# A change to a kernel

A Trainium2 kernel in Tile. Each change is traced through the code before it is run; then its result is given, and at the end why.

## The inputs

From the reference program:

~~~python
D_MODEL = 1024
BATCH = 1
SEQ = 512
DEPTH = 1
S5_WIDTH = D_MODEL // 2
S5_GROUP_SIZE = 16
S5_GROUPS = S5_WIDTH // S5_GROUP_SIZE
S5_STATE = 64
S5_DT_MIN = 1e-3
S5_DT_MAX = 1e-1
POOL_WIDTH = D_MODEL // 2
POOL_WINDOWS = (2, 4, 8, 16)
POOL_GROUP_SIZE = POOL_WIDTH // len(POOL_WINDOWS)
ATTN_HEADS = 16
HEAD_DIM = 64
ATTN_WIDTH = ATTN_HEADS * HEAD_DIM
ATTN_PATTERNS = ((128, 1), (512, 4), (2048, 16))
ATTN_BLOCK = 64
N_BRANCHES = 3
IN_WIDTH = S5_WIDTH + POOL_WIDTH + 3 * ATTN_WIDTH + N_BRANCHES * D_MODEL
D_FF = 4 * D_MODEL
NORM_EPS = 1e-6
NEG_INF = -1e30
kernel_name = 'hybrid_s5_pool_dilated_attn_encoder'
_drawn_inputs = setup_inputs
def setup_inputs(seed: int = 0) -> dict:
    key = jax.random.key(seed)
    ks = jax.random.split(key, 24)
    f32 = jnp.float32
    def nrm(k, shape, scale):
        return jax.random.normal(k, shape, f32) * scale
    G, N, P = S5_GROUPS, S5_STATE, S5_GROUP_SIZE
    n_idx = jnp.arange(N, dtype=f32)
    return {
        'x': nrm(ks[0], (BATCH, SEQ, D_MODEL), 1.0),
        'norm_mix': 1.0 + nrm(ks[1], (DEPTH, D_MODEL), 0.02),
        'w_in': nrm(ks[2], (DEPTH, D_MODEL, IN_WIDTH), D_MODEL ** -0.5),
        's5_lam_re': -0.5 + nrm(ks[3], (DEPTH, 2, G, N), 0.01),
        's5_lam_im': math.pi * n_idx + nrm(ks[4], (DEPTH, 2, G, N), 0.01),
        's5_log_dt': jax.random.uniform(ks[5], (DEPTH, 2, G), f32, math.log(S5_DT_MIN), math.log(S5_DT_MAX)),
        's5_b_re': nrm(ks[6], (DEPTH, 2, G, N, P), (2 * P) ** -0.5),
        's5_b_im': nrm(ks[7], (DEPTH, 2, G, N, P), (2 * P) ** -0.5),
        's5_c_re': nrm(ks[8], (DEPTH, 2, G, P, N), N ** -0.5),
        's5_c_im': nrm(ks[9], (DEPTH, 2, G, P, N), N ** -0.5),
        's5_d': nrm(ks[10], (DEPTH, S5_WIDTH), 1.0),
        's5_w_glu': nrm(ks[11], (DEPTH, S5_WIDTH, S5_WIDTH), S5_WIDTH ** -0.5),
        'pool_w': nrm(ks[12], (DEPTH, len(POOL_WINDOWS), POOL_GROUP_SIZE, POOL_GROUP_SIZE), POOL_GROUP_SIZE ** -0.5),
        'pool_scale': 1.0 + nrm(ks[13], (DEPTH, POOL_WIDTH), 0.1),
        'w_branch_s5': nrm(ks[14], (DEPTH, S5_WIDTH, D_MODEL), S5_WIDTH ** -0.5),
        'w_branch_pool': nrm(ks[15], (DEPTH, POOL_WIDTH, D_MODEL), POOL_WIDTH ** -0.5),
        'w_branch_attn': nrm(ks[16], (DEPTH, ATTN_WIDTH, D_MODEL), ATTN_WIDTH ** -0.5),
        'w_out': nrm(ks[17], (DEPTH, D_MODEL, D_MODEL), D_MODEL ** -0.5),
        'norm_mlp': 1.0 + nrm(ks[18], (DEPTH, D_MODEL), 0.02),
        'w_up': nrm(ks[19], (DEPTH, D_MODEL, D_FF), D_MODEL ** -0.5),
        'w_down': nrm(ks[20], (DEPTH, D_FF, D_MODEL), D_FF ** -0.5),
        'norm_final': 1.0 + nrm(ks[21], (D_MODEL,), 0.02),
    }
def setup_inputs(seed=0):
    import zlib
    import numpy as np
    out = dict(_drawn_inputs(seed))
    spreads = {}
    factors = {'norm_mix': 4.517,
     's5_lam_re': 8.0,
     's5_b_re': 3.334,
     's5_b_im': 3.39,
     's5_c_re': 3.368,
     's5_c_im': 3.361,
     'norm_mlp': 3.419,
     'norm_final': 2.757}
    for name, (base, spread) in spreads.items():
        noise = np.random.default_rng([zlib.crc32(name.encode()), seed]).standard_normal(out[name].shape)
        drawn = base * np.exp(spread * noise) if base else spread * noise
        out[name] = jnp.asarray(drawn.astype(out[name].dtype))
    for name, factor in factors.items():
        out[name] = (out[name] * factor).astype(out[name].dtype)
    return out
~~~

## The kernel

This version passes the check below. Parts that the changes do not touch are left out, as marked.

~~~python
from contextlib import ExitStack
import numpy as np
import concourse.bass as bass
import concourse.tile as tile
from concourse import mybir
from concourse._compat import with_exitstack
F32 = mybir.dt.float32
F32R = mybir.dt.float32r
I32 = mybir.dt.int32
AF = mybir.ActivationFunctionType
ALU = mybir.AluOpType
PSUM = bass.MemoryType.PSUM
MUL, ADD, SUB = ALU.mult, ALU.add, ALU.subtract
L = 512
D = 1024
H = 16
DFF = 4096
EPS = 1e-6
MAGIC = 12582912.0
LOG2E = 1.4426950408889634
LN2_HI = 0.693359375
LN2_LO = -2.12194440054690583e-4
TWO_PI_A = 6.28125
TWO_PI_B = 0.0019350051879882812
TWO_PI_C = 3.0199157e-07
# ... lines 26 to 33 stand in the diff
    return list(t.ap[0])
@with_exitstack
def trunk(ctx: ExitStack, tc: tile.TileContext, a: dict, out, dbg=None):
    nc = tc.nc
    VE, SE, GE, TE, SP = nc.vector, nc.scalar, nc.gpsimd, nc.tensor, nc.sync
    dbg = dbg or {}
    ctx.enter_context(tc.manual_schedule())
    def pool(name, bufs=1, **kw):
        return ctx.enter_context(tc.tile_pool(name=name, bufs=bufs, reuse_waits="tile", **kw))
    def fr(t):
        return t.bitcast(F32)
    def dump(name, t):
        if name in dbg:
            SP.dma_start(out=dbg[name], in_=t)
# ... lines 48 to 53 stand in the diff
    ps_p = pool("ps", 8, space=PSUM)
    def z(dt=F32, n=512):
        t = z_p.tile([128, 512], dt, tag="z", name="z")
        return t if n == 512 else t[:, 0:n]
    def zr():
        return z(F32R)
    def ps():
        return ps_p.tile([128, 512], F32, tag="ps", name="ps")
    def sm(n=1):
        t = small.tile([128, 4], F32, tag="sm", name="sm")
        return t[:, 0:n]
    def raw():
        return raw_p.tile([128, 1024], F32, tag="raw", name="raw")
    def copy(eng, o, i, scale=1.0):
        if eng is SE:
            SE.activation(out=o, in_=i, func=AF.Copy, scale=scale)
        elif scale != 1.0:
            eng.tensor_scalar(out=o, in0=i, scalar1=scale, scalar2=1.0, op0=MUL, op1=MUL)
        else:
            eng.tensor_copy(out=o, in_=i)
    def tt(o, i, j, op, eng=None):
        (eng or VE).tensor_tensor(out=o, in0=i, in1=j, op=op)
    def stt(o, i, s, j, op0, op1):
        VE.scalar_tensor_tensor(out=o, in0=i, scalar=s, in1=j, op0=op0, op1=op1)
    def ts(o, i, s1, s2, op0, op1, eng=None):
        (eng or VE).tensor_scalar(out=o, in0=i, scalar1=s1, scalar2=s2, op0=op0, op1=op1)
    def split(h, l, src, scale=1.0, he=None, le=None):
        copy(he or SE, h, src, scale)
        if scale != 1.0:
            stt(l, src, scale, fr(h), MUL, SUB)
        else:
            tt(l, src, fr(h), SUB, le)
    def mm3(o, wh, wl, xh, xl, first, last):
        TE.matmul(o, wh, xh, start=first, stop=False)
        TE.matmul(o, wh, xl, start=False, stop=False)
        TE.matmul(o, wl, xh, start=False, stop=last)
# ... lines 90 to 92 left out
    def later(n, f):
        clock[1] += 1
        put_off.append((clock[0] + n, clock[1], f))
    def tick():
        clock[0] += 1
        due = sorted(x for x in put_off if x[0] <= clock[0])
        if due:
            put_off[:] = [x for x in put_off if x[0] > clock[0]]
            for _, _, f in due:
                f()
        for b in background:
            if b[0] <= clock[0]:
                try:
                    b[0] = clock[0] + (next(b[1]) or 1)
                except StopIteration:
                    b[0] = None
        background[:] = [b for b in background if b[0] is not None]
    def start(gen):
        background.append([clock[0] + 1, gen])
    def finish():
        while background:
            tick()
    def run(qs):
        for q in qs:
            q()
            tick()
    pieces = []
    state = {"raw": 0, "split": 0}
    raws, splits = {}, {}
    def add_piece(src, kind="w"):
        pieces.append((src, kind))
        return len(pieces) - 1
    def raw_to(i):
        while state["raw"] <= min(i, len(pieces) - 1):
            k = state["raw"]
            src = pieces[k][0]
            A, B = src.shape[1], src.shape[2]
            r = raw()[:, 0:A * B].rearrange("p (a b) -> p a b", a=A)
            SP.dma_start(out=r, in_=src)
            raws[k] = r
            state["raw"] += 1
    def split_ops():
        i = state["split"]
        state["split"] += 1
        src, kind = pieces[i]
        A, B = src.shape[1], src.shape[2]
        box = {}
        def high():
            r = box["r"] = raws.pop(i)
            if kind == "z":
                box["h"] = [zr() for _ in range(A)]
                box["l"] = [zr() for _ in range(A)]
                for k in range(A):
                    copy(SE, box["h"][k], r[:, k])
            else:
                h = w_p.tile([128, 1024], F32R, tag="wh", name="wh")[:, 0:A * B].rearrange("p (a b) -> p a b", a=A)
                copy(SE, h, r)
                box["h3"] = h
                box["h"] = [h[:, k] for k in range(A)]
        def low():
            r = box["r"]
            if kind == "z":
                for k in range(A):
                    tt(box["l"][k], r[:, k], fr(box["h"][k]), SUB)
            else:
                l = w_p.tile([128, 1024], F32R, tag="wl", name="wl")[:, 0:A * B].rearrange("p (a b) -> p a b", a=A)
                tt(l, r, fr(box["h3"]), SUB)
                box["l"] = [l[:, k] for k in range(A)]
            splits[i] = (box["h"], box["l"])
            raw_to(i + NRAW)
        return high, low
    def split_now(n=1):
        for _ in range(n):
            for f in split_ops():
                f()
    def use(i):
        j = i + 1
        while j < len(pieces) - 1 and pieces[j][1] == "z":
            j += 1
        d = 1
        while state["split"] <= min(j, len(pieces) - 1):
            hi, lo = split_ops()
            later(d, hi)
            later(d + 1, lo)
            d += 3
        return splits[i]
    def cols(w, c0, n=128):
        return w[:, c0:c0 + n].rearrange("(k p) f -> p k f", p=128)
    def rows(w, k0, nk, c0, n=512):
# ... lines 182 to 188 stand in the diff
        if i == 1:
            P_s5.append(add_piece(cols(w_in, 384)))
        P_qk.append((add_piece(cols(w_in, C_K + 128 * i)), add_piece(cols(w_in, C_Q + 128 * i))))
    P_pool = [add_piece(cols(w_in, C_POOL + 128 * j)) for j in range(4)]
    P_c1 = [(add_piece(cols(w_in, C_G + 2048 + 128 * m)), add_piece(cols(a["w_branch_attn"], 128 * m))) for m in range(8)]
    P_c2, P_c3 = [], []
    for lst, off, w in ((P_c2, 1024, a["w_branch_pool"]), (P_c3, 0, a["w_branch_s5"])):
        for m in range(0, 8, 2):
            g = [add_piece(cols(w_in, C_G + off + 128 * (m + i))) for i in range(2)]
            lst.append((g, add_piece(cols(w, 128 * m, 256))))
    P_wo = [[], []]
    for i in range(4):
        for hf in range(2):
            P_wo[hf].append(add_piece(rows(w_out, 2 * i, 2, 512 * hf), "wz"[hf]))
    P_up, P_dn = [], []
    for g in range(4):
        P_up.append([add_piece(cols(w_up, 1024 * g + 128 * m)) for m in range(8)])
        P_dn.append([[], []])
        for x in range(8):
            i, hf = (x // 2, x % 2) if g == 3 else (x % 4, x // 4)
            P_dn[g][hf].append(add_piece(rows(w_down, 8 * g + 2 * i, 2, 512 * hf), "wz"[hf] if g == 3 else "w"))
    ident = const.tile([128, 128], F32, name="ident")
    mhalf = const.tile([128, 1], F32, name="mhalf")
    GE.memset(mhalf, -0.5)
    def gvec(name):
# ... lines 214 to 470 stand in the diff
        n = len(ks)
        def quantum(i):
            if i == 0:
                box["w"] = use(pi)
                box["p"] = ps()
            hs, ls = box["w"]
            wh, wl = hs[i], ls[i]
            if sub is not None:
                wh, wl = wh[:, sub], wl[:, sub]
            mm3(box["p"], wh, wl, hT[ks[i]], lT[ks[i]], i == 0, i == n - 1)
# ... lines 481 to 488 stand in the diff
        def f(up):
            us = z().rearrange("p (s c) -> p s c", s=8)
            copy(SE, us.rearrange("p s c -> p c s"), up.rearrange("p (c s) -> p c s", s=8))
            SP.dma_start(out=Ud[128 * j:128 * j + 128, :], in_=us.rearrange("p s c -> p (s c)"))
        return f
    def load_U(j):
        U = z().rearrange("p (g c) -> p g c", g=8)
        for s in range(8):
            SP.dma_start(
                out=U[16 * s:16 * s + 16],
                in_=ap(Ud, 128 * j * 512 + s * 64, [[512, 16], [16 * 512, 8], [1, 64]]),
            )
        return U
    for j in range(3):
        run(unit_quanta(P_s5[j], xT_h, xT_l, s5_u_done(j)))
    finish()
    PT, Bb, A8 = s5c
    prep_p.release()
    att_p = tc.alloc_tile_pool(name="att", bufs=1, side="right", reuse_waits="tile")
    qst, khh, kll, T_t = {}, {}, {}, {}
    def k_done(i):
        def f(p):
            def part_(b):
                h = 2 * i + b
                u, o = slice(64 * b, 64 * b + 64), slice(64 - 64 * b, 128 - 64 * b)
                kh, kl = khh[h], kll[h] = zr(), zr()
                copy(SE, kh[u], p[u])
                copy(SE, kh[o], p[u])
                later(1, lambda: tt(kl[u], p[u], fr(kh[u]), SUB))
                later(1, lambda: tt(kl[o], p[u], fr(kh[u]), SUB))
            part_(0)
            later(2, lambda: part_(1))
        return f
    def q_done(i):
        def f(p):
            def part_(b):
                h = 2 * i + b
                u, o = slice(64 * b, 64 * b + 64), slice(64 - 64 * b, 128 - 64 * b)
                qs = qst[h] = zr()
                copy(SE, qs[u], p[u], 0.125)
                stt(qs[o], p[u], 0.125, fr(qs[u]), MUL, SUB)
            part_(0)
            later(2, lambda: part_(1))
        return f
    def load_T(h):
        t = att_p.tile([128, 896], F32, tag="T", name="T", bufs=2)
        SP.dma_start(out=t, in_=a["ttab"][h])
        T_t[h] = t
    probs = {}
    mx, den = {}, {}
    def s_quantum(h, t):
        def f():
            if t == 0:
                mx[h], den[h] = sm(4), sm(4)
                probs[h] = []
            p = ps()
            lh = qst[h][:, t * 128:t * 128 + 128]
            TE.matmul(p, lh, khh[h], start=True, stop=False)
            TE.matmul(p, lh, kll[h], start=False, stop=True)
            s = att_p.tile([128, 512], F32, tag="S", name="S", bufs=12)
            o = 384 - 128 * t
            VE.tensor_tensor_reduce(out=s, in0=p, in1=T_t[h][:, o:o + 512], scale=1.0, scalar=-3e38,
                                    op0=ADD, op1=ALU.max, accum_out=mx[h][:, t:t + 1])
            probs[h].append(s)
            nm = sm()
            ts(nm, mx[h][:, t:t + 1], -1.0, 1.0, MUL, MUL)
            def ex():
                SE.activation(out=s, in_=s, func=AF.Exp, bias=nm, accum_out=den[h][:, t:t + 1])
            def norm():
                rd = sm(4)
                VE.reciprocal(out=rd, in_=den[h])
                for i in range(4):
                    ts(probs[h][i], probs[h][i], rd[:, i:i + 1], 1.0, MUL, MUL, GE)
            later(2, ex)
            if t == 3:
                later(4, norm)
# ... lines 565 to 568 left out
        def f():
            p = ps()
            for t in range(4):
                TE.transpose(p[:, t * 128:t * 128 + 128], probs[h][t][:, kt * 128:kt * 128 + 128], ident)
            o = z()
            copy(VE if evac_i[0] % 4 == 3 else SE, o, p)
            evac_i[0] += 1
            pts[h, kt] = o
# ... lines 577 to 580 left out
        def f():
            if kt == 0:
                avp[i] = ps()
            for b in range(2):
                h = 2 * i + b
                c = h % 8 * 64
                TE.matmul(avp[i][64 * b:64 * b + 64], vt[kt][h // 8][:, c:c + 64], pts[h, kt],
                          start=kt == 0, stop=kt == 3)
            if kt == 3:
                h, l = yT_h[i], yT_l[i] = zr(), zr()
                copy(SE, h, avp[i])
                later(1, lambda: tt(l, avp[i], fr(h), SUB))
# ... lines 593 to 595 left out
        for ri in range(2):
# ... lines 597 to 610 left out
        def f():
            p = ps()
            sp = p.rearrange("p (r g c) -> p r g c", r=2, g=4)
            for ri in range(2):
                for gp in range(4):
                    for gpar in range(2):
                        g = 2 * gp + gpar
                        TE.matmul(sp[64 * gpar:64 * gpar + 64, ri, gp], W[ri][:, 64 * g:64 * g + 64], U[:, g],
                                  start=True, stop=True)
            copy(VE, XS[:, :, :, d, 4 * j:4 * j + 4].rearrange("p c r g -> p r g c"), sp)
# ... lines 621 to 641 left out
        def f(p):
            upool.append(z())
            copy(SE, upool[g], p)
# ... lines 645 to 665 left out
        left, right = win // 2, win // 2 - 1
# ... lines 667 to 762 left out
    SP.dma_start(out=icnt, in_=ap(a["icnt"], 0, [[0, 128], [16, 4], [1, 16]]))
    psc = pl_p.tile([128, 4], F32, name="psc")
    SP.dma_start(out=psc, in_=a["pool_scale"])
    pwr = pl_p.tile([128, 4, 128], F32, name="pwr")
    SP.dma_start(out=pwr, in_=a["pool_w"].rearrange("g c d -> c g d"))
# ... lines 768 to 771 left out
    acc = {}
    def gate(pi, hTl):
        box = {}
# ... lines 775 to 779 left out
        def f(p):
            if stage == 0:
                acc[m] = z()
                stt(acc[m], box["th"], 1.0, p, ADD, MUL)
                return
            t = box["th"]
            stt(t, t, 1.0, p, ADD, MUL)
            if stage == 1:
                tt(acc[m], acc[m], t, ADD, GE)
            else:
                tt(acc[m], acc[m], t, ADD)
                h, l = mT_h[m], mT_l[m] = zr(), zr()
                def fin():
                    copy(SE, h, acc[m], 0.5)
                    later(1, lambda: stt(l, acc[m], 0.5, fr(h), MUL, SUB))
                later(1, fin)
# ... lines 796 to 886 left out
    SP.dma_start(out=dgs, in_=a["s5_dq"])
    SP.dma_start(out=i16, in_=a["ident16"])
    Y2, Y_h, Y_l = {}, {}, {}
    def s5_yT(b):
        for gpar in range(2):
            YT[2 * b + gpar] = z()
        for th in range(2):
            p = ps()
            tp = p.rearrange("p (t a c) -> p t a c", t=4, a=2)
# ... lines 896 to 901 left out
        xs = (2 * b, 2 * b + 1)
        ts_ = {x: z() for x in xs}
# ... lines 904 to 935 left out
    def glu(x):
# ... lines 937 to 941 left out
        def fin():
# ... lines 943 to 945 left out
            ys_h[x], ys_l[x] = zr(), zr()
            later(1, lambda: split(ys_h[x], ys_l[x], t, 0.25))
        later(1, fin)
    vq = {}
    def s5_script():
        yield from s5_V(0)
        vq[0][0]()
        yield 5
        yield from s5_V(1)
# ... lines 955 to 957 left out
        yield from s5_V(2)
# ... lines 959 to 962 left out
        yield from s5_V(3)
# ... lines 964 to 970 left out
        yield from s5_yT(1)
# ... lines 972 to 975 left out
    for m in range(8):
# ... lines 977 to 980 left out
        box, qs = gate(P_c1[m][0], None)
        run(qs)
        run(unit_quanta(P_c1[m][1], yT_h, yT_l, branch_done(box, m, 0)))
    for stage, P, yh, yl in ((1, P_c2, ypool_h, ypool_l), (2, P_c3, ys_h, ys_l)):
        for n, (gs, b) in enumerate(P):
            boxes = []
            for pi in gs:
                box, qs = gate(pi, None)
                boxes.append(box)
# ... lines 990 to 992 left out
            for i, m in enumerate((2 * n, 2 * n + 1)):
                run(unit_quanta(b, yh, yl, branch_done(boxes[i], m, stage), ks=range(4), sub=slice(128 * i, 128 * i + 128)))
    pl_p.release()
    right1.release()
    h_p = tc.alloc_tile_pool(name="h", bufs=1, side="right", reuse_waits="tile")
    h_t = [h_p.tile([128, 1024], F32, name=f"h{t}") for t in range(4)]
    for t in range(4):
        SP.dma_start(out=h_t[t], in_=a["x"][t * 128:t * 128 + 128, :])
    g_mlp = gvec("norm_mlp")
    def add_h(t, hf, p):
        o = h_t[t][:, 512 * hf:512 * hf + 512]
        tt(o, p, o, ADD)
    for _ in range(4):
        tick()
    mh = [mT_h[m] for m in range(8)]
    ml = [mT_l[m] for m in range(8)]
    def add_all(hf, acc):
# ... lines 1010 to 1017 stand in the diff
        for k in range(8):
            hs, ls = splits[P[k // 2]]
            mm3(p, lh[k][:, o], ll[k][:, o], hs[k % 2], ls[k % 2], k == 0, k == 7)
            tick()
            if k == 6 and mid:
                mid()
        return p
    hn_t = {}
# ... lines 1026 to 1043 stand in the diff
        hn_t[t] = hn_tile()
        first_squares(t, hn_t[t])
        add_h(t, 1, p)
        norm_rows(t, g_mlp, hn_t[t])
    g_fin = gvec("norm_final")
    def relu2(p, aT_h, aT_l):
        r, h, l = z(), zr(), zr()
        aT_h.append(h)
        aT_l.append(l)
        SE.activation(out=r, in_=p, func=AF.Relu)
        later(1, lambda: tt(r, r, r, MUL))
        later(2, lambda: copy(SE, h, r))
        later(3, lambda: tt(l, r, fr(h), SUB))
    for g in range(4):
        aT_h, aT_l = [], []
        m0 = 0
        if g == 0:
            us = []
            for half in range(2):
                o = slice(256 * half, 256 * half + 256)
                for m in range(2):
                    if half == 0:
                        us.append((splits[P_up[0][0]] if m == 0 else use(P_up[0][1]), ps()))
                    (hs, ls), p = us[m]
                    for k in range(8):
                        mm3(p[:, o], hs[k], ls[k], hT_h[k][:, o], hT_l[k][:, o], k == 0, k == 7)
# ... lines 1070 to 1076 stand in the diff
        for m in range(m0, 8):
            run(unit_quanta(P_up[g][m], hT_h, hT_l, lambda p: relu2(p, aT_h, aT_l)))
        add_all(0, tokmajor(P_dn[g][0], aT_h, aT_l))
        if g < 3:
            add_all(1, tokmajor(P_dn[g][1], aT_h, aT_l))
    for t in range(4):
        p = tok_inner(P_dn[3][1], aT_h, aT_l, t)
        o = hn_tile()
        first_squares(t, o)
        add_h(t, 1, p)
        norm_rows(t, g_fin, o)
        SP.dma_start(out=out[t * 128:t * 128 + 128, :], in_=o)
    h_p.release()
def _layout(inp):
# ... lines 1091 to 1098 stand in the diff
    perm = lambda w: f(w.reshape(2, 8, 2, 16, -1).transpose(0, 2, 1, 3, 4).reshape(512, -1))
    d["w_branch_s5"] = perm(inp["w_branch_s5"][0])
    wg = perm(inp["s5_w_glu"][0])
    d["w_glu"] = f(perm(f(wg.T)).T)
    d["pool_scale"] = f(inp["pool_scale"][0].reshape(4, 128).T)
    d["s5_lam_re"] = f(inp["s5_lam_re"].reshape(64, 64))
    d["s5_lam_im"] = f(inp["s5_lam_im"].reshape(64, 64))
    d["s5_log_dt"] = f(inp["s5_log_dt"].reshape(64, 1))
    for c in ("re", "im"):
        b = inp["s5_b_" + c][0]
        d["s5_bn_" + c] = f(b.transpose(0, 2, 1, 3).reshape(2, 64, 512))
        d["s5_bq_" + c] = f(b.reshape(2, 4, 8, 64, 16).transpose(1, 0, 4, 2, 3).reshape(4, 2, 16, 512))
        cc = inp["s5_c_" + c][0]
        d["s5_cn_" + c] = f(cc.reshape(2, 4, 8, 16, 64).transpose(1, 4, 0, 2, 3).reshape(4, 64, 256))
    dq = np.zeros((4, 32, 8), np.float32)
    dq[:, :16] = inp["s5_d"][0].reshape(4, 2, 4, 16).transpose(2, 3, 0, 1).reshape(4, 16, 8)
    d["s5_dq"] = f(dq.reshape(128, 8))
    d["ident"] = np.eye(128, dtype=np.float32)
    i16 = np.zeros((4, 32, 16), np.float32)
    i16[:, :16] = np.eye(16, dtype=np.float32)
    d["ident16"] = f(i16.reshape(128, 16))
# ... lines 1120 to 1125 left out
    ic = np.ones((4, 16), np.float64)
    t = np.arange(L)
    for g in range(4):
        win = 2 << g
        left, right = win // 2, win // 2 - 1
        cnt = np.minimum(t + right + 1, L) - np.maximum(t - left, 0)
        ic[g, 0:left] = 1.0 / cnt[0:left]
        if right:
            ic[g, 8:8 + right] = 1.0 / cnt[L - right:]
    d["icnt"] = f(ic.astype(np.float32))
    return d
def kernel(**inputs):
    import concourse.bacc as _bacc
    from concourse.bass_utils import run_bass_kernel_spmd as _run
# ... lines 1140 to 1145 left out
    o = nc.dram_tensor("out_0_dram", (L, D), F32, kind="ExternalOutput").ap()
# ... lines 1147 to 1149 left out
    return r.results[0]["out_0_dram"].reshape(1, L, D)
~~~

## The check

Each version is built for the chip and then run in the instruction-level simulator with its race detector on. The run must end, and the outputs must be finite and agree with the reference within bounds. A version can fail by a data race, a semaphore race, a deadlock, NaN or inf, wrong values, a read of memory that it has not written, or a refusal by the build. The simulator fills memory that was never written with NaN and refuses most reads of bytes that still belong to an earlier tile. Tile gives a tile its slot at its first write; tiles of one tag take their slots in the order in which the code first writes them, while other ready work may be reordered; a deadlock over slots is found when the kernel is built. The race detector takes semaphore waits and drains, with what follows from them, as order. Queue order serves between TensorE's matmuls and transposes, except in the row-tile case below; on another engine it does not order a compute instruction's write after an earlier compute instruction's read, whatever the distance. It also counts as data races, when nothing orders them, two engines on one PSUM bank and 32-partition quadrant, reads included; two matmuls from different row tiles of one tiling mode into one bank and quadrant; and two Pool instructions in which different Q7 cores both read or both write the same 16 partitions, the cores being counted from each operand's start partition. A wait on an engine's compute instruction covers its earlier compute instructions. Most reads of SBUF or PSUM bytes last written under another tensor's name are refused, padding included.

## Change 1, to the kernel above

~~~diff
--- before.py
+++ after.py
@@ -26,8 +26,9 @@
 INV_2PI = 0.15915494309189535
 PI = 3.1415925
 GELU_C = 0.7978845608028654
-NZ = 58
+NZ = 42
 NRAW = 3
+PACE = 0.35
 def ap(t, off, dims):
     return bass.AP(t.tensor, t.offset + off, dims)
 def part(t):
@@ -48,6 +49,7 @@
     const = pool("const")
     gv_p = pool("gv")
     small = pool("small", 24)
+    xT_p = pool("xT")
     raw_p = pool("raw", NRAW)
     w_p = pool("w", 2)
     z_p = pool("z", NZ)
@@ -182,7 +184,7 @@
         return w[k0 * 128:(k0 + nk) * 128, c0:c0 + n].rearrange("(k p) f -> p k f", p=128)
     w_in, w_out, w_up, w_down = a["w_in"], a["w_out"], a["w_up"], a["w_down"]
     C_POOL, C_Q, C_K, C_V, C_G = 512, 1024, 2048, 3072, 4096
-    P_v = [[add_piece(rows(w_in, 2 * i, 2, C_V + 512 * hf), "z" if hf == 0 else "w") for i in range(4)] for hf in range(2)]
+    P_v = [[add_piece(rows(w_in, 2 * i, 2, C_V + 512 * hf)) for i in range(4)] for hf in range(2)]
     P_s5 = [add_piece(cols(w_in, 128 * j)) for j in range(3)]
     P_qk = []
     for i in range(8):
@@ -214,257 +216,311 @@
         g = gv_p.tile([128, D], F32, tag="g", name="g")
         SP.dma_start(out=g, in_=ap(a[name], 0, [[0, 128], [1, D]]))
         return g
-    def rstd(ss):
-        ms = sm()
-        ts(ms, ss, 1.0 / D, EPS, MUL, ADD, GE)
-        rs = sm()
-        tt(rs, ms, mhalf, ALU.pow, GE)
-        return rs
     def to_feature(src, hT, lT, t):
         for q in range(2):
             p = ps()
+            p3 = p.rearrange("p (k t) -> p k t", k=4)
             for k in range(4):
-                TE.transpose(p[:, k * 128:k * 128 + 128], src[:, (4 * q + k) * 128:(4 * q + k + 1) * 128], ident)
-            for k in range(4):
-                o = slice(t * 128, t * 128 + 128)
-                split(hT[4 * q + k][:, o], lT[4 * q + k][:, o], p[:, k * 128:k * 128 + 128])
+                TE.transpose(p3[:, k], src[:, (4 * q + k) * 128:(4 * q + k + 1) * 128], ident)
+            o = (slice(None), slice(4 * q, 4 * q + 4), slice(t * 128, t * 128 + 128))
+            split(hT[o], lT[o], p3)
     right1 = tc.alloc_tile_pool(name="s5", bufs=1, side="right", reuse_waits="tile")
     prep_p = tc.alloc_tile_pool(name="prep", bufs=1, side="right", reuse_waits="tile")
     XS = right1.tile([128, 64, 2, 2, 16], F32, name="XS")
     Ud = tc.dram_tile([512, 512], F32, name="Ud")
     Fd = tc.dram_tile([2, 8, 4, 2, 512], F32, name="Fd")
     Kd = tc.dram_tile([512, 240], F32, name="Kd")
-    xT_h = [zr() for _ in range(8)]
-    xT_l = [zr() for _ in range(8)]
-    xts = []
-    def load_x(t):
-        x = w_p.tile([128, 1024], F32, tag=("wh", "wl")[t % 2], name="xt")
-        SP.dma_start(out=x, in_=a["x"][t * 128:t * 128 + 128, :])
-        xts.append(x)
-    load_x(0)
+    gT = const.tile([128, 8], F32, name="gT")
+    SP.dma_start(out=gT, in_=a["norm_mix"])
+    xT, xg_h, xg_l = {}, {}, {}
+    def load_xT(k):
+        xT[k] = z()
+        SP.dma_start(out=xT[k], in_=a["xT"][128 * k:128 * k + 128, :])
+    def split_xT(k):
+        h, l = xg_h[k], xg_l[k] = zr(), zr()
+        g = gT[:, k:k + 1]
+        SE.activation(out=h, in_=xT[k], func=AF.Copy, scale=g)
+        stt(l, xT[k], g, fr(h), MUL, SUB)
+    load_xT(0)
+    raw_to(0)
+    load_xT(1)
+    load_xT(2)
+    raw_to(1)
+    load_xT(3)
+    load_xT(4)
+    raw_to(2)
+    for k in range(5, 8):
+        load_xT(k)
     SP.dma_start(out=ident, in_=a["ident"])
-    g_mix = gvec("norm_mix")
-    raw_to(1)
-    load_x(1)
-    raw_to(2)
+    split_xT(0)
+    split_now()
+    split_xT(1)
+    rows_ss = small.tile([128, 2, 4], F32, name="rows_ss")
+    rows_rs = small.tile([128, 4], F32, name="rows_rs")
+    R = const.tile([128, 512], F32, name="R")
+    ones = const.tile([128, 128], F32, name="ones")
+    VE.memset(ones, 1.0)
+    xh_ = xT_p.tile([128, 8, L], F32R, tag="h", name="xh")
+    xl_ = xT_p.tile([128, 8, L], F32R, tag="l", name="xl")
+    xT_h, xT_l = [xh_[:, k] for k in range(8)], [xl_[:, k] for k in range(8)]
+    def norm1():
+        xs = []
+        for t in range(4):
+            for hf in range(2):
+                x = z()
+                SP.dma_start(out=x, in_=a["x"][t * 128:t * 128 + 128, 512 * hf:512 * hf + 512])
+                xs.append(x)
+            yield 2
+        yield 6
+        for i, x in enumerate(xs):
+            SE.activation(out=x, in_=x, func=AF.Square, accum_out=rows_ss[:, i % 2, i // 2:i // 2 + 1])
+            yield 1
+        s2 = sm(4)
+        tt(s2, rows_ss[:, 0], rows_ss[:, 1], ADD, GE)
+        ts(s2, s2, 1.0 / D, EPS, MUL, ADD, GE)
+        mh4 = mhalf.to_broadcast([128, 4])
+        tt(rows_rs, s2, mh4, ALU.pow, GE)
+        yield 3
+        rb = z()
+        for t in range(4):
+            ts(rb[:, t * 128:t * 128 + 128], ones, rows_rs[:, t:t + 1], 1.0, MUL, MUL)
+        yield 2
+        p = ps()
+        for t in range(4):
+            o = slice(t * 128, t * 128 + 128)
+            TE.transpose(p[:, o], rb[:, o], ident)
+        yield 1
+        copy(SE, R, p)
+        yield 1
+        for k in range(8):
+            tt(xT[k], xT[k], R, MUL, GE)
+            yield 2
+            g = gT[:, k:k + 1]
+            SE.activation(out=xT_h[k], in_=xT[k], func=AF.Copy, scale=g)
+            stt(xT_l[k], xT[k], g, fr(xT_h[k]), MUL, SUB)
     vt = [[None] * 2 for _ in range(4)]
     def v_evac(t, hf, p):
         vt[t][hf] = z()
-        copy(SE, vt[t][hf], p)
-    def norm1(t):
-        x = xts[t]
-        sq = prep_p.tile([128, 1024], F32, tag="sq", name="sq")
-        ss = sm()
-        SE.activation(out=sq, in_=x, func=AF.Square, accum_out=ss)
-        rs = rstd(ss)
-        stt(x, x, rs, g_mix, MUL, MUL)
-    norm1(0)
-    split_now()
-    load_x(2)
-    load_x(3)
-    to_feature(xts[0], xT_h, xT_l, 0)
-    split_now()
-    norm1(1)
-    split_now()
-    for t in range(4):
-        p = ps()
-        o = slice(t * 128, t * 128 + 128)
-        for k in range(8):
-            hs, ls = splits[P_v[0][k // 2]]
-            mm3(p, xT_h[k][:, o], xT_l[k][:, o], hs[k % 2], ls[k % 2], k == 0, k == 7)
-            if t == 0 and k == 2:
-                split_now()
-            if k == 4 and t < 3:
-                to_feature(xts[t + 1], xT_h, xT_l, t + 1)
-                if t < 2:
-                    norm1(t + 2)
-            if t == 3 and k == 4:
-                split_now()
-            tick()
-        v_evac(t, 0, p)
-    def tokmajor(P, lhs_h, lhs_l):
+        SE.activation(out=vt[t][hf], in_=p, func=AF.Copy, scale=rows_rs[:, t:t + 1])
+    def tokmajor(P, lhs_h, lhs_l, ahead=None):
         acc = [ps() for _ in range(4)]
         n = 2 * len(P)
         for k in range(n):
             if k % 2 == 0:
                 hs, ls = use(P[k // 2])
+            if ahead:
+                ahead(k)
             for t in range(4):
                 o = slice(t * 128, t * 128 + 128)
                 mm3(acc[t], lhs_h[k][:, o], lhs_l[k][:, o], hs[k % 2], ls[k % 2], k == 0, k == n - 1)
                 tick()
         return acc
+    def v_ahead(k):
+        if k < 6:
+            later(1, lambda: split_xT(k + 2))
+        if k == 1:
+            start(norm1())
     s5c = []
     def s5_prep():
+        ops = []
+        def rec(cost, f):
+            ops.append((cost, f))
+        def pause(n):
+            ops.append((None, n))
+        def ts_(o, i, s1, s2, op0, op1, c=0.2):
+            rec(c, lambda: ts(o, i, s1, s2, op0, op1))
+        def stt_(o, i, s, j, op0, op1):
+            rec(0.22, lambda: stt(o, i, s, j, op0, op1))
+        def tt_(o, i, j, op, c=0.22):
+            rec(c, lambda: tt(o, i, j, op))
+        def cp_(o, i, c=0.2):
+            rec(c, lambda: VE.tensor_copy(out=o, in_=i))
+        def dma_(o, i):
+            rec(0.0, lambda: SP.dma_start(out=o, in_=i))
+        def set_(o, v):
+            rec(0.1, lambda: VE.memset(o, v))
         lre = prep_p.tile([64, 64], F32, name="lre")
         lim = prep_p.tile([64, 64], F32, name="lim")
         ldt = prep_p.tile([64, 1], F32, name="ldt")
-        SP.dma_start(out=lre, in_=a["s5_lam_re"])
-        SP.dma_start(out=lim, in_=a["s5_lam_im"])
-        SP.dma_start(out=ldt, in_=a["s5_log_dt"])
+        dma_(lre, a["s5_lam_re"])
+        dma_(lim, a["s5_lam_im"])
+        dma_(ldt, a["s5_log_dt"])
+        pause(8)
         cnt = [0]
         def tl(n=64):
             cnt[0] += 1
             return prep_p.tile([64, n], F32, name=f"sp{cnt[0]}")
-        def neg(o, i):
-            ts(o, i, -1.0, 1.0, MUL, MUL)
+        def neg(o, i, c=0.2):
+            ts_(o, i, -1.0, 1.0, MUL, MUL, c)
         def rnd(o, i, mul, add=0.0):
-            ts(o, i, mul, add, MUL, ADD)
-            ts(o, o, MAGIC, -MAGIC, ADD, ADD)
+            ts_(o, i, mul, add, MUL, ADD)
+            ts_(o, o, MAGIC, -MAGIC, ADD, ADD)
         def exp_to(o, x, n):
             xc, k, r, p = tl(n), tl(n), tl(n), tl(n)
-            ts(xc, x, -87.0, 88.0, ALU.max, ALU.min)
+            ts_(xc, x, -87.0, 88.0, ALU.max, ALU.min)
             rnd(k, xc, LOG2E)
-            stt(r, k, -LN2_HI, xc, MUL, ADD)
-            stt(r, k, -LN2_LO, r, MUL, ADD)
-            ts(p, r, 1.0 / 5040, 1.0 / 720, MUL, ADD)
-            tt(p, p, r, MUL)
-            yield
+            stt_(r, k, -LN2_HI, xc, MUL, ADD)
+            stt_(r, k, -LN2_LO, r, MUL, ADD)
+            ts_(p, r, 1.0 / 5040, 1.0 / 720, MUL, ADD)
+            tt_(p, p, r, MUL)
             for c in (1.0 / 120, 1.0 / 24, 1.0 / 6, 0.5, 1.0):
-                stt(p, p, c, r, ADD, MUL)
-            yield
-            ts(k, k, 127.0, 8388608.0, ADD, MUL)
+                stt_(p, p, c, r, ADD, MUL)
+            ts_(k, k, 127.0, 8388608.0, ADD, MUL)
             ki = prep_p.tile([64, n], I32, name=f"ki{n}")
-            VE.tensor_copy(out=ki, in_=k)
-            stt(o, p, 1.0, ki.bitcast(F32), ADD, MUL)
-        yield
+            cp_(ki, k)
+            stt_(o, p, 1.0, ki.bitcast(F32), ADD, MUL)
         dt = tl(1)
-        yield from exp_to(dt, ldt, 1)
+        exp_to(dt, ldt, 1)
         xre, th, er, sn, cs = tl(), tl(), tl(), tl(), tl()
-        ts(xre, lre, dt, 1.0, MUL, MUL)
-        ts(th, lim, dt, 1.0, MUL, MUL)
-        yield from exp_to(er, xre, 64)
-        for o, quarter in ((sn, 0.0), (cs, 0.25)):
+        ts_(xre, lre, dt, 1.0, MUL, MUL)
+        ts_(th, lim, dt, 1.0, MUL, MUL)
+        args = []
+        for quarter in (0.0, 0.25):
             k, r = tl(), tl()
             rnd(k, th, INV_2PI, quarter)
-            stt(r, k, -TWO_PI_A, th, MUL, ADD)
-            stt(r, k, -TWO_PI_B, r, MUL, ADD)
-            stt(r, k, -TWO_PI_C, r, MUL, ADD)
+            stt_(r, k, -TWO_PI_A, th, MUL, ADD)
+            stt_(r, k, -TWO_PI_B, r, MUL, ADD)
+            stt_(r, k, -TWO_PI_C, r, MUL, ADD)
             if quarter:
-                ts(r, r, PI / 2, PI, ADD, ALU.min)
-            ts(r, r, PI, -PI, ALU.min, ALU.max)
-            yield
-            SE.activation(out=o, in_=r, func=AF.Sin)
-            yield
+                ts_(r, r, PI / 2, PI, ADD, ALU.min)
+            ts_(r, r, PI, -PI, ALU.min, ALU.max)
+            args.append(r)
+        exp_to(er, xre, 64)
+        for o, r in zip((sn, cs), args):
+            rec(0.0, lambda o=o, r=r: SE.activation(out=o, in_=r, func=AF.Sin))
+        pause(3)
         P = prep_p.tile([64, 9, 2, 64], F32, name="P")
-        VE.memset(P[:, 0, 0], 1.0)
-        VE.memset(P[:, 0, 1], 0.0)
-        tt(P[:, 1, 0], er, cs, MUL)
-        tt(P[:, 1, 1], er, sn, MUL)
+        set_(P[:, 0, 0], 1.0)
+        set_(P[:, 0, 1], 0.0)
+        tt_(P[:, 1, 0], er, cs, MUL)
+        tt_(P[:, 1, 1], er, sn, MUL)
         m2 = prep_p.tile([64, 8, 2, 64], F32, name="m2")
+        m3 = prep_p.tile([64, 8, 2, 64], F32, name="m3")
         sg = prep_p.tile([64, 2, 64], F32, name="sg")
-        m3 = prep_p.tile([64, 8, 2, 64], F32, name="m3")
         def cmul(dst, e0, n, br, bi, add=True):
             neg(sg[:, 0], bi)
-            VE.tensor_copy(out=sg[:, 1], in_=bi)
+            cp_(sg[:, 1], bi)
             sw = P[:, e0, 1]
             sw = ap(sw, 0, [part(sw), [128, n], [-64, 2], [1, 64]])
-            tt(m2[:, :n], sw, ap(sg, 0, [part(sg), [0, n], [64, 2], [1, 64]]), MUL)
-            tt(dst, P[:, e0:e0 + n], ap(br, 0, [part(br), [0, n], [0, 2], [1, 64]]), MUL)
+            c = 0.1 + 0.14 * n
+            tt_(m2[:, :n], sw, ap(sg, 0, [part(sg), [0, n], [64, 2], [1, 64]]), MUL, c)
+            tt_(dst, P[:, e0:e0 + n], ap(br, 0, [part(br), [0, n], [0, 2], [1, 64]]), MUL, c)
             if add:
-                tt(dst, dst, m2[:, :n], ADD)
-        yield
+                tt_(dst, dst, m2[:, :n], ADD, c)
         cmul(P[:, 2:3], 1, 1, P[:, 1, 0], P[:, 1, 1])
-        yield 2
         cmul(P[:, 3:5], 1, 2, P[:, 2, 0], P[:, 2, 1])
-        yield 2
         cmul(P[:, 5:9], 1, 4, P[:, 4, 0], P[:, 4, 1])
-        yield 4
         den, t1, t2, fre, fim, am = tl(), tl(), tl(), tl(), tl(), tl()
-        tt(t1, lre, lre, MUL)
-        tt(t2, lim, lim, MUL)
-        tt(t1, t1, t2, ADD)
-        VE.reciprocal(out=den, in_=t1)
-        yield
-        ts(am, P[:, 1, 0], -1.0, 1.0, ADD, MUL)
-        tt(t1, am, lre, MUL)
-        tt(t2, P[:, 1, 1], lim, MUL)
-        tt(t1, t1, t2, ADD)
-        tt(fre, t1, den, MUL)
-        yield
-        tt(t1, P[:, 1, 1], lre, MUL)
-        tt(t2, am, lim, MUL)
-        tt(t1, t1, t2, SUB)
-        tt(fim, t1, den, MUL)
-        yield 2
+        tt_(t1, lre, lre, MUL)
+        tt_(t2, lim, lim, MUL)
+        tt_(t1, t1, t2, ADD)
+        rec(0.5, lambda: VE.reciprocal(out=den, in_=t1))
+        ts_(am, P[:, 1, 0], -1.0, 1.0, ADD, MUL)
+        t3, t4 = tl(), tl()
+        tt_(t3, am, lre, MUL)
+        tt_(t4, P[:, 1, 1], lim, MUL)
+        tt_(t3, t3, t4, ADD)
+        tt_(fre, t3, den, MUL)
+        tt_(t3, P[:, 1, 1], lre, MUL)
+        tt_(t4, am, lim, MUL)
+        tt_(t3, t3, t4, SUB)
+        tt_(fim, t3, den, MUL)
         Fw = prep_p.tile([64, 8, 2, 64], F32, name="Fw")
         cmul(m3, 1, 8, fre, fim, False)
-        yield 5
-        tt(Fw[32:64], m3[32:64], m2[32:64], ADD)
+        tt_(Fw[32:64], m3[32:64], m2[32:64], ADD, 1.1)
         rv = Fw[0:32, 7]
         rv = ap(rv, 0, [part(rv), [-128, 8], [1, 128]])
-        tt(rv, m3[0:32].rearrange("p e r n -> p e (r n)"), m2[0:32].rearrange("p e r n -> p e (r n)"), ADD)
+        tt_(rv, m3[0:32].rearrange("p e r n -> p e (r n)"), m2[0:32].rearrange("p e r n -> p e (r n)"), ADD, 1.1)
         for d in range(2):
             for ri in range(2):
-                SP.dma_start(
-                    out=ap(Fd, ri * 32768 + d * 2048, [[64, 32], [4096, 8], [1, 64]]),
-                    in_=Fw[d * 32:(d + 1) * 32, :, ri],
-                )
-        yield 4
+                dma_(ap(Fd, ri * 32768 + d * 2048, [[64, 32], [4096, 8], [1, 64]]), Fw[d * 32:(d + 1) * 32, :, ri])
         pv = m3
         PT = []
         for i in range(2):
             if i == 0:
-                VE.tensor_copy(out=pv[:, :, 0], in_=P[:, 0:8, 0])
-                neg(pv[:, :, 1], P[:, 0:8, 1])
+                cp_(pv[:, :, 0], P[:, 0:8, 0], 0.4)
+                neg(pv[:, :, 1], P[:, 0:8, 1], 0.4)
             else:
-                neg(pv[:, :, 0], P[:, 0:8, 1])
-                neg(pv[:, :, 1], P[:, 0:8, 0])
-            yield 4
-            tp = ps().rearrange("p (e g) -> p e g", e=8)
-            for e in range(8):
-                TE.transpose(tp[:, e], pv[:, e].rearrange("p r n -> p (r n)"), ident[0:64, 0:64])
-            yield
+                neg(pv[:, :, 0], P[:, 0:8, 1], 0.4)
+                neg(pv[:, :, 1], P[:, 0:8, 0], 0.4)
+            pause(1)
+            box = {}
+            def tr(i=i, box=box):
+                tp = box["p"] = ps().rearrange("p (e g) -> p e g", e=8)
+                for e in range(8):
+                    TE.transpose(tp[:, e], pv[:, e].rearrange("p r n -> p (r n)"), ident[0:64, 0:64])
             o = right1.tile([128, 8, 2, 32], F32, name=f"PT{i}")
-            VE.tensor_copy(out=o[:, :, 0], in_=tp[:, :, 0:32])
-            src = tp[:, 7, 32:64]
-            VE.tensor_copy(out=o[:, :, 1], in_=ap(src, 0, [part(src), [-64, 8], [1, 32]]))
+            def ev(o=o, box=box):
+                tp = box["p"]
+                VE.tensor_copy(out=o[:, :, 0], in_=tp[:, :, 0:32])
+                src = tp[:, 7, 32:64]
+                VE.tensor_copy(out=o[:, :, 1], in_=ap(src, 0, [part(src), [-64, 8], [1, 32]]))
+            rec(0.0, tr)
+            pause(1)
+            rec(0.8, ev)
             PT.append(o)
-        yield
         ff = prep_p.tile([64, 2, 2, 64], F32, name="ff")
-        VE.tensor_copy(out=ff[:, 0, 0], in_=fre)
-        VE.tensor_copy(out=ff[:, 0, 1], in_=fre)
+        cp_(ff[:, 0, 0], fre)
+        cp_(ff[:, 0, 1], fre)
         neg(ff[:, 1, 0], fim)
-        VE.tensor_copy(out=ff[:, 1, 1], in_=fim)
-        tp = ps().rearrange("p (e g) -> p e g", e=8)
-        yield 2
-        for i in range(2):
-            TE.transpose(tp[:, i], ff[:, i].rearrange("p r n -> p (r n)"), ident[0:64, 0:64])
-        TE.transpose(tp[:, 2], P[:, 8].rearrange("p r n -> p (r n)"), ident[0:64, 0:64])
-        yield
+        cp_(ff[:, 1, 1], fim)
+        pause(1)
+        box = {}
         fs = prep_p.tile([128, 2, 64], F32, name="fs")
-        VE.tensor_copy(out=fs, in_=tp[:, 0:2])
+        A8 = right1.tile([128, 2, 2, 2, 16], F32, name="A8")
         Bb = right1.tile([128, 65, 16], F32, name="Bb")
-        VE.memset(Bb[:, 64], 0.0)
+        def tr2():
+            tp = box["p"] = ps().rearrange("p (e g) -> p e g", e=8)
+            for i in range(2):
+                TE.transpose(tp[:, i], ff[:, i].rearrange("p r n -> p (r n)"), ident[0:64, 0:64])
+            TE.transpose(tp[:, 2], P[:, 8].rearrange("p r n -> p (r n)"), ident[0:64, 0:64])
+        def ev2():
+            tp = box["p"]
+            VE.tensor_copy(out=fs, in_=tp[:, 0:2])
+            for gp in range(2):
+                o = slice(gp * 64, gp * 64 + 64)
+                for ri in range(2):
+                    src = tp[ri * 64:ri * 64 + 64, 2]
+                    src = ap(src, gp, [part(src), [32, 2], [2, 16]])
+                    if ri == 0:
+                        VE.tensor_copy(out=A8[o, 0, 0], in_=src)
+                        VE.tensor_copy(out=A8[o, 0, 1], in_=src)
+                    else:
+                        ts(A8[o, 1, 0], src, -1.0, 1.0, MUL, MUL)
+                        VE.tensor_copy(out=A8[o, 1, 1], in_=src)
+        rec(0.0, tr2)
+        pause(1)
+        rec(1.2, ev2)
+        set_(Bb[:, 64], 0.0)
+        bs = [(z(), z()) for _ in range(2)]
         for dd in range(2):
-            b1, b2 = z(), z()
             for i, (x1, x2) in enumerate((("s5_bn_re", "s5_bn_im"), ("s5_bn_im", "s5_bn_re"))):
                 o = slice(i * 64, i * 64 + 64)
-                SP.dma_start(out=b1[o], in_=a[x1][dd])
-                SP.dma_start(out=b2[o], in_=a[x2][dd])
-            yield 2
+                dma_(bs[dd][0][o], a[x1][dd])
+                dma_(bs[dd][1][o], a[x2][dd])
+        pause(8)
+        v3 = lambda t: t.rearrange("p (g q) -> p g q", q=16)
+        for dd in range(2):
+            b1, b2 = bs[dd]
             def bq(i):
                 t = fs[:, i, 32 * dd:32 * dd + 32]
                 return ap(t, 0, [part(t), [1, 32], [0, 16]])
-            v3 = lambda t: t.rearrange("p (g q) -> p g q", q=16)
             o = Bb[:, 32 * dd:32 * dd + 32]
-            tt(v3(b2), v3(b2), bq(1), MUL)
-            yield
-            tt(o, v3(b1), bq(0), MUL)
-            tt(o, o, v3(b2), ADD)
-        yield
-        A8 = right1.tile([128, 2, 2, 2, 16], F32, name="A8")
-        for gp in range(2):
-            o = slice(gp * 64, gp * 64 + 64)
-            for ri in range(2):
-                src = tp[ri * 64:ri * 64 + 64, 2]
-                src = ap(src, gp, [part(src), [32, 2], [2, 16]])
-                if ri == 0:
-                    VE.tensor_copy(out=A8[o, 0, 0], in_=src)
-                    VE.tensor_copy(out=A8[o, 0, 1], in_=src)
-                else:
-                    neg(A8[o, 1, 0], src)
-                    VE.tensor_copy(out=A8[o, 1, 1], in_=src)
+            tt_(v3(b2), v3(b2), bq(1), MUL, 0.6)
+            tt_(o, v3(b1), bq(0), MUL, 0.6)
+            tt_(o, o, v3(b2), ADD, 0.6)
         s5c.extend((PT, Bb, A8))
+        spent = 0.0
+        for cost, f in ops:
+            if cost is None:
+                spent = 0.0
+                yield f
+                continue
+            f()
+            spent += cost
+            if spent > PACE:
+                spent = 0.0
+                yield
     def unit_quanta(pi, hT, lT, done, ks=range(8), sub=None):
         box = {}
         q = []
@@ -481,8 +537,11 @@
             if i == n - 1:
                 done(box["p"])
         return [lambda i=i: quantum(i) for i in range(n)]
+    acc0 = tokmajor(P_v[0], xg_h, xg_l, v_ahead)
+    for t in range(4):
+        later(1 + t, lambda t=t: v_evac(t, 0, acc0[t]))
     start(s5_prep())
-    acc = tokmajor(P_v[1], xT_h, xT_l)
+    acc = tokmajor(P_v[1], xg_h, xg_l)
     for t in range(4):
         later(1 + t, lambda t=t: v_evac(t, 1, acc[t]))
     def s5_u_done(j):
@@ -1010,8 +1069,9 @@
         for t in range(4):
             later(1 + t, lambda t=t: add_h(t, hf, acc[t]))
     add_all(0, tokmajor(P_wo[0], mh, ml))
-    hT_h = [zr() for _ in range(8)]
-    hT_l = [zr() for _ in range(8)]
+    hh_ = xT_p.tile([128, 8, L], F32R, tag="h", name="hh")
+    hl_ = xT_p.tile([128, 8, L], F32R, tag="l", name="hl")
+    hT_h, hT_l = [hh_[:, k] for k in range(8)], [hl_[:, k] for k in range(8)]
     def tok_inner(P, lh, ll, t, mid=None):
         p = ps()
         o = slice(t * 128, t * 128 + 128)
@@ -1026,18 +1086,19 @@
     def norm_rows(t, g, o):
         s2 = sm()
         SE.activation(out=o[:, 512:1024], in_=h_t[t][:, 512:1024], func=AF.Square, accum_out=s2)
-        s1 = ss_t[t]
-        tt(s1, s1, s2, ADD, GE)
-        rs = rstd(s1)
+        ts(s2, s2, ss_t[t], 1.0 / D, ADD, MUL, GE)
+        rs = sm()
+        tt(rs, s2, mhalf, ALU.pow, GE)
         stt(o, h_t[t], rs, g, MUL, MUL)
     ss_t = {}
     def first_squares(t, o):
         ss_t[t] = sm()
         SE.activation(out=o[:, 0:512], in_=h_t[t][:, 0:512], func=AF.Square, accum_out=ss_t[t])
+        ts(ss_t[t], ss_t[t], 1.0, D * EPS, MUL, ADD, GE)
     def hn_tile():
         return h_p.tile([128, 1024], F32, tag="hn", name="hn", bufs=2)
     for t in range(4):
-        mid = (lambda: to_feature(hn_t[t - 1], hT_h, hT_l, t - 1)) if t >= 1 else None
+        mid = (lambda: to_feature(hn_t[t - 1], hh_, hl_, t - 1)) if t >= 1 else None
         if t == 2:
             later(0, split_now)
         p = tok_inner(P_wo[1], mh, ml, t, mid)
@@ -1070,7 +1131,7 @@
                         if k % 2 == 1 and half == 1:
                             tick()
                 if half == 0:
-                    to_feature(hn_t[3], hT_h, hT_l, 3)
+                    to_feature(hn_t[3], hh_, hl_, 3)
             for m in range(2):
                 relu2(us[m][1], aT_h, aT_l)
             m0 = 2
@@ -1091,8 +1152,9 @@
     f = np.ascontiguousarray
     d = {}
     d["x"] = f(inp["x"].reshape(L, D))
-    for n in ("norm_mix", "norm_mlp"):
-        d[n] = f(inp[n].reshape(D))
+    d["xT"] = f(d["x"].T)
+    d["norm_mix"] = f(inp["norm_mix"].reshape(8, 128).T)
+    d["norm_mlp"] = f(inp["norm_mlp"].reshape(D))
     d["norm_final"] = f(inp["norm_final"])
     for n in ("w_in", "w_branch_pool", "w_branch_attn", "w_out", "w_up", "w_down", "pool_w"):
         d[n] = f(inp[n][0])
~~~

### Trace

1. Hunks in order.
- Constants: `NZ` 58 to 42 (slots of tag "z"); `PACE` added.
- New pool `xT`, one buffer per tag.
- `P_v[0]` pieces change from kind "z" to "w" (tags "wh", "wl", 2 slots each).
- Large hunk: `rstd` removed; `to_feature` splits 3-D views; `xT[k]`, `xg_h`, `xg_l` in "z"; `xh_`, `xl_` [128, 8, 512] in tags "h", "l"; `norm1` a background generator; `v_evac` scales by `rows_rs`; `s5_prep` records and replays.
- Both V halves run through `tokmajor`.
- `hh_`, `hl_` reuse tags "h", "l".
- `norm_rows` and `first_squares`: epsilon moved.
- `to_feature` callers pass `hh_`, `hl_`.
- Layout: `xT` added, `norm_mix` becomes [128, 8].

2. SBUF per partition. "z" shrinks by 16 × 2 KiB = 32 KiB; `xT` adds 2 × 16 KiB = 32 KiB. `R` adds 2048 B, `ones` 512 B, `gT` 32 B. In `small`, with 24 buffers and default tags, `rows_ss` (32 B) and `rows_rs` (16 B, padded to 32) add 2 × 24 × 32 = 1536 B. The 4 KiB `sq` leaves `prep`, but that pool is released early. Later phases grow by about 4 KiB. The other pools are left out, so no total can be formed.

3. Do "wh"/"wl" slots suffice with `P_v[0]` as "w"? `split_now()` splits piece 0. `use(0)` schedules piece 1 at +1, +2. `use(1)` at k=2 (clock 8) returns `splits[1]` and schedules piece 2, whose slot belongs to piece 0, last read at k=1. Two slots cover it. `raw_to(0..2)` fills three raw slots; `low` of piece 0 asks for raw 3 after reading raw 0.

4. `v_ahead(k)` for k=0..5 schedules `split_xT(2..7)` one tick later, at clocks 1, 5, ..., 21; `xg_h[k+2]` is first read eight ticks on. Keys 0 and 1 are split beforehand.

5. Timeline of `norm1`. It starts at k=1 (clock 4), first run at 5. Loads at 5, 7, 9, 11; `yield 6` at 13; squares at 19 to 26; `rows_rs` at 27; `rb` at 30; transposes at 32; `R` at 33; scaling of `xT[k]` at 34, 36, ..., 48, and the last split at 50. `tokmajor(P_v[0])` ends at clock 32; `v_evac(t, 0, ...)` runs at 33 to 36, after `rows_rs` is written. `xT_h` is first read after clock 64. The in-place `tt(xT[k], xT[k], R, MUL, GE)` comes after `split_xT(7)` at 21, so `xg` holds unscaled data.

6. "z" count. At clock 21: 8 `xT` + 16 `xg` + 8 `xs` = 32, less the `xs` already squared. `rb` comes after all `xs` are dead. From 33 on: 8 + 16 + `rb` + 4 `vt` = 29 at most; later 16 `xg` + 8 `vt` + 4 `bs` = 28. All under 42. Previously 16 slots of the 58 were held by `xT_h/l` or `hT_h/l`, so the middle phases keep 42. Between the last gate and the old `hT` allocation the passing code had up to 58: there `mT` takes 16, the "z" pieces of `P_wo[1]` 4 × 4 = 16, plus remains of `acc` and `ys`. The `ys` tiles die at the last branch unit, so 32 plus a few remain.

7. PSUM slots, tag "ps", 8 banks. `acc0` holds 4. At clock 32, inside the last tick of the first `tokmajor`, `norm1` writes its `p`: 5 live. Then `acc` takes 4 more: is that 9 against 8? At k=0, t=0 `acc[0]` is written (6 live), and tick 33 issues `v_evac(0, 0)` and `copy(SE, R, p)`, freeing two. `acc[3]` at clock 35 finds `acc0[0..2]` and `p` read. Afterwards `acc` holds 4 and `tr`/`tr2` one each, written and read in the order `tr`, `ev`, `tr`, `ev`, `tr2`, `ev2`. No cycle forms.

8. Values of the first norm. `rows_ss[:, i % 2, i // 2]` with i = 2t + hf fills all 8 columns, each by one `accum_out`. `rows_rs[p, t]` is the factor of token 128t + p. `rb[p, 128t + j] = rows_rs[p, t]`; transposed, `R[j, 128t + p]` is that factor on every partition, matching the token columns of `xT[k]`. `gT[p, k] = norm_mix[128k + p]` matches the feature rows. V is token-major, so `scale=rows_rs[:, t:t + 1]` per partition is right. In `split_xT`, h = x·g rounded and l = x·g − h. The four transposes into one bank accumulate nothing.

9. New operands. `mh4 = mhalf.to_broadcast([128, 4])` is a zero-step SBUF input on GpSimd; the Trainium skill does not say whether that is refused for `pow`. All new GpSimd operands lie in SBUF and start at partition 0, so each Q7 core keeps its 16 partitions. `AF.Copy` with a pointer `scale`: the Trainium skill, page "ScalarE: Activation LUTs", allows [128,1] pointer scales in general, and `g` is fp32 [128,1]. `ts(s2, s2, ss_t[t], 1.0 / D, ADD, MUL, GE)` has one pointer scalar from SBUF. In `split`, `tt(l, src, fr(h), SUB)` has one PSUM input, and shapes [128, 4, 128] agree on all three operands.

10. Replay in `s5_prep`. `rec` lambdas close over their own arguments; loops bind `o`, `r`, `box` as defaults. `tr2`/`ev2` use the last `box = {}`, assigned before the replay. `pv` is `m3`: the overwrite for i=1 follows `tr` of i=0 in replay order. `bs` tiles are created at the first `next` but take slots at their DMA. All "z" tiles are still written in code order. `t3`, `t4` reproduce `fre`, `fim`. `s5c.extend` runs before the replay, and `finish()` drains the generator before `prep_p.release()`. `VE.memset(ones, 1.0)` writes a fresh tile; its reader is a later VectorE op with a tracked dependency.

11. Tags "h", "l" with one slot. `hh_` is first written in `to_feature(hn_t[0], ...)`, after the last gate matmul has read `xh_` in program order. Is stale `xh_` data read under the new name? At g=0, half 0 reads columns 0:256, written for t=0, 1; t=2 comes from `mid` at t=3; t=3 from `to_feature(hn_t[3], hh_, hl_, 3)` before half 1. Each read follows its write.

12. Second norm. `ss_t = s1 + D·EPS`, then (s2 + ss_t)/D = mean + EPS, raised to −0.5. Equal to the removed `rstd`, whose printed callers are all gone.

13. Weighing. No printed line forces a fault. The possible ones, in order of meeting: a build refusal (the 4 KiB of growth, the broadcast `pow`, the pointer scale on Copy), then a "z" slot deadlock in the left-out middle. The riskiest new access is the ninth PSUM tile around clock 32, closed by `later(1 + t, lambda t=t: v_evac(t, 0, acc0[t]))` and `copy(SE, R, p)`. The version is expected to pass.

Verdict before the run: it passes the check (chance of passing: 66 in 100).

### Result

The version was refused by the build.

~~~text
ValueError: Not enough space for pool "att" with 31 kb per partition, max_allocated=0 in MemoryType.SB. There was 28.875 kb per partition left
  Pool allocated at kernel.py:566
  line 1210, in kernel: trunk(tc, aps, o)
~~~

## Trying a fix

Pool "att" asks for 31 KiB: two "T" tiles of 3584 B and twelve "S" tiles of 2048 B. Only 28.875 KiB is left, so 2.125 KiB is missing. The cut of `NZ` to 42 pays exactly for `xT_p`, 32 KiB each way. What remains is step 2's growth: `R`, `ones` and `gT` in `const`, 2592 B, and `rows_ss` and `rows_rs`, each 24 times in `small`, 1536 B; together 4128 B, which stays reserved through every later phase. Without it 32.906 KiB would be left. The new `const` and `small` lines set the refusal off. A repair must free at least 2176 B before "att" opens, or shrink "att" by as much. All five tiles are dead by `prep_p.release()`, so `prep_p` can hold them; cutting `NZ` further would risk a slot deadlock.

~~~diff
--- before.py
+++ after.py
@@ -231,5 +231,5 @@
     Fd = tc.dram_tile([2, 8, 4, 2, 512], F32, name="Fd")
     Kd = tc.dram_tile([512, 240], F32, name="Kd")
-    gT = const.tile([128, 8], F32, name="gT")
+    gT = prep_p.tile([128, 8], F32, name="gT")
     SP.dma_start(out=gT, in_=a["norm_mix"])
     xT, xg_h, xg_l = {}, {}, {}
@@ -256,8 +256,8 @@
     split_now()
     split_xT(1)
-    rows_ss = small.tile([128, 2, 4], F32, name="rows_ss")
-    rows_rs = small.tile([128, 4], F32, name="rows_rs")
-    R = const.tile([128, 512], F32, name="R")
-    ones = const.tile([128, 128], F32, name="ones")
+    rows_ss = prep_p.tile([128, 2, 4], F32, name="rows_ss")
+    rows_rs = prep_p.tile([128, 4], F32, name="rows_rs")
+    R = prep_p.tile([128, 512], F32, name="R")
+    ones = prep_p.tile([128, 128], F32, name="ones")
     VE.memset(ones, 1.0)
     xh_ = xT_p.tile([128, 8, L], F32R, tag="h", name="xh")
~~~

All 4128 B leave the lasting pools, so "att" finds about 32.9 KiB for its 31. The printed tiles of `prep_p` come to about 27.3 KiB, which fits the same room before "att". `finish()` drains `norm1`, and the second half's `v_evac` calls are issued within the 24 following quanta, so no tile is read after the release. The left-out phases could still run out of 42 "z" slots, the main remaining risk. Chance of passing: 80 in 100.

The patched version passed the check.

The pass confirms that "att" now finds room and that no later phase meets a refusal or a deadlock over the 42 "z" slots; the patched version was not run on a chip. The patch cures the fault and gives up no part of the change. The run shows no free total, so the 32.9 KiB is only arithmetic. The moves of `gT`, `rows_ss` and `rows_rs` were not tested alone: `R` and `ones` by themselves free 2560 B.

## Why change 1 failed

The deciding rule comes from the message: a pool must fit in the SBUF left by the pools live when it is allocated. Before the change the same `att` pool fitted with likely about 1952 B to spare. The 4 KiB saved by dropping `sq` lies in `prep`, which is released before `att` is allocated, so it does not help there.

On a chip. The build refuses this version, so no program exists and nothing reaches a chip.

The trace in hindsight. Step 2 went wrong. It counted the growth correctly, about 4 KiB, then stopped: "The other pools are left out, so no total can be formed." Every pool that the printed code has live at `att_p = tc.alloc_tile_pool(...)` is printed with its tiles: `const` 3136, `gv` 4096, `small` likely 2304, `xT` 32768, `raw` 12288, `w` 16384, `z` 86016, `s5` 25152. They sum to 182144 B. The Trainium skill, page "SBUF — State Buffer", gives about 208 KiB usable (about 212,800 B), which leaves about 30,700 B against the 31744 B of `att`. The message reports about 1,100 B less still, likely from tiles in left-out lines. No step sized `att`.

Step 13 listed the growth as a possible refusal but gave it little weight. Its sentence "No printed line forces a fault" was false: the printed tiles alone overfill SBUF at `att`. Its other suspicions (the broadcast `pow`, the pointer scale on Copy, the "z" slots) concern operations and a slot count that the patched version keeps, and it passes.

To carry over. When a change adds tiles to a pool that is still live when a later pool is allocated, sum in bytes every pool live at each later pool allocation and compare with usable SBUF, even for a few KiB of growth. Space saved in a pool released before that allocation does not offset it.
